# A change to a kernel

A Trainium2 kernel in raw Bass. Each change is traced through the code before it is run; then its result is given, and at the end why.

## The inputs

From the reference program:

~~~python
D_MODEL = 1024
BATCH = 1
SEQ = 512
DEPTH = 1
MEM_LEN = 256
EPS = 1e-6
POOL_WINDOWS = (2, 4, 8, 16)
POOL_GROUPS = len(POOL_WINDOWS)
POOL_GROUP_DIM = D_MODEL // 8
POOL_WIDTH = POOL_GROUPS * POOL_GROUP_DIM
MAX_WINDOW = max(POOL_WINDOWS)
SWA_HEAD_DIM = 64
SWA_HEADS = D_MODEL // SWA_HEAD_DIM
SWA_KV_HEADS = 2
SWA_GROUP = SWA_HEADS // SWA_KV_HEADS
SWA_WIDTH = SWA_HEADS * SWA_HEAD_DIM
SWA_KV_WIDTH = SWA_KV_HEADS * SWA_HEAD_DIM
WINDOW = 128
BLOCK = 128
ROPE_THETA = 10000.0
MEM_HEADS = 4
MEM_HEAD_DIM = D_MODEL // 8
MEM_WIDTH = MEM_HEADS * MEM_HEAD_DIM
N_BRANCHES = 3
IN_WIDTH = POOL_WIDTH + SWA_WIDTH + 2 * SWA_KV_WIDTH + MEM_WIDTH + N_BRANCHES * D_MODEL
PEER_HEADS = 8
N_KEYS = 128
N_EXPERTS = N_KEYS * N_KEYS
PEER_KEY_DIM = 256
PEER_HALF = PEER_KEY_DIM // 2
PEER_TOPK = 16
PEER_CHUNK = 128
NEG_INF = -1e30
kernel_name = "hybrid_pool_swa_mem_peer_block"
_drawn_inputs = setup_inputs
def setup_inputs(seed: int = 0) -> dict:
    key = jax.random.key(seed)
    ks = jax.random.split(key, 24)
    L, D = DEPTH, D_MODEL
    nrm = jax.random.normal
    x = nrm(ks[0], (BATCH, SEQ, D), jnp.float32)
    mem = nrm(ks[1], (BATCH, MEM_LEN, D), jnp.float32)
    positions = (jnp.arange(SEQ, dtype=jnp.int32)[None, :]
                 + jax.random.randint(ks[2], (BATCH, 1), 0, 1024, dtype=jnp.int32))
    return {
        "x": x,
        "mem": mem,
        "positions": positions,
        "norm1_g": 1.0 + 0.05 * nrm(ks[3], (L, D), jnp.float32),
        "mem_norm_g": 1.0 + 0.05 * nrm(ks[4], (L, D), jnp.float32),
        "w_in": nrm(ks[5], (L, D, IN_WIDTH), jnp.float32) * D ** -0.5,
        "w_pool": nrm(ks[6], (L, POOL_GROUPS, POOL_GROUP_DIM, POOL_GROUP_DIM), jnp.float32) * POOL_GROUP_DIM ** -0.5,
        "pool_scale": 1.0 + 0.1 * nrm(ks[7], (L, POOL_WIDTH), jnp.float32),
        "attn_sinks": 0.5 * nrm(ks[8], (L, SWA_HEADS), jnp.float32),
        "w_mem_kv": nrm(ks[9], (L, D, 2 * MEM_WIDTH), jnp.float32) * D ** -0.5,
        "w_branch_pool": nrm(ks[10], (L, POOL_WIDTH, D), jnp.float32) * POOL_WIDTH ** -0.5,
        "w_branch_swa": nrm(ks[11], (L, SWA_WIDTH, D), jnp.float32) * SWA_WIDTH ** -0.5,
        "w_branch_mem": nrm(ks[12], (L, MEM_WIDTH, D), jnp.float32) * MEM_WIDTH ** -0.5,
        "w_out": nrm(ks[13], (L, D, D), jnp.float32) * D ** -0.5,
        "norm2_g": 1.0 + 0.05 * nrm(ks[14], (L, D), jnp.float32),
        "peer_w_q": nrm(ks[15], (L, D, PEER_HEADS * PEER_KEY_DIM), jnp.float32) * D ** -0.5,
        "peer_sub_keys": nrm(ks[16], (L, PEER_HEADS, 2, N_KEYS, PEER_HALF), jnp.float32) * PEER_HALF ** -0.5,
        "peer_u": nrm(ks[17], (L, N_EXPERTS, D), jnp.float32) * D ** -0.5,
        "peer_v": nrm(ks[18], (L, N_EXPERTS, D), jnp.float32) * 0.5,
        "final_norm_g": 1.0 + 0.05 * nrm(ks[19], (D,), jnp.float32),
    }
def setup_inputs(seed=0):
    import zlib
    import numpy as np
    out = dict(_drawn_inputs(seed))
    spreads = {}
    factors = {'mem_norm_g': 3.722, 'attn_sinks': 8.0}
    for name, (base, spread) in spreads.items():
        noise = np.random.default_rng([zlib.crc32(name.encode()), seed]).standard_normal(out[name].shape)
        drawn = base * np.exp(spread * noise) if base else spread * noise
        out[name] = __import__('jax').numpy.asarray(drawn.astype(out[name].dtype))
    for name, factor in factors.items():
        out[name] = (out[name] * factor).astype(out[name].dtype)
    return out
~~~

## The kernel

This version passes the check below. Parts that the changes do not touch are left out, as marked.

~~~python
import math
from contextlib import ExitStack
import concourse.bass as bass
import numpy as np
from concourse import mybir
T, D, P = 512, 1024, 128
TT, KC = T // P, D // P
M = 256
MT = M // P
TD = T - P
DENSE = slice(P, T)
HEAD, WINDOW = 64, 128
POOL_WINDOWS = (2, 4, 8, 16)
PAD = max(POOL_WINDOWS)
# ... lines 15 to 17 left out
NI = NEXP // P
# ... lines 19 to 21 left out
S_K, S_V, S_VM = 0, 1, 10
S_POOL, S_KM = (2, 3, 5, 7), (4, 6, 8, 9)
POOL_BANK, KM_BANK, VM_BANK = (0, 1, 0, 1), (2, 3, 2, 0), (3, 4)
K_BANK, V_BANK, ROW_BANK = 4, 5, 7
X_PIECES = ((0, 1), (1, 2), (2, 4), (4, 6), (6, 8))
S_Q, S_QM, S_GATE = 14, 22, 26
GATE_CHUNKS = 5
GATE_BANKS, BRANCH_BANKS = (0, 2, 3), (1, 5, 4)
S_OUT = S_GATE + GATE_CHUNKS * KC
S_PQ = S_OUT + KC
S_U = S_PQ + 2 * PEER_H
S_EV = S_U + NI
# ... lines 34 to 40 stand in the diff
I_TAIL = NI - I_PLAIN - I_GATES
TOK_I = TD // I_GATES
STAGE_T = 48
BLOCKS = TD // STAGE_T
PER = STAGE_T // TOK_I
GROUP = 8
SMALLS = 3
QUARTERED = 28
# ... lines 49 to 71 left out
def build(nc, dram, out):
# ... lines 73 to 75 left out
    with ExitStack() as ctx:
# ... lines 77 to 80 left out
        class Place:
            def __init__(self, at):
                self.at = at
            def __call__(self, name, shape, dt=f32):
                size = int(np.prod(shape)) * (2 if dt == f16 else 4)
                line = 512 if size % 512 == 0 else 64
                at = (arena_at + self.at + line - 1) // line * line
# ... lines 88 to 93 left out
        hT_hi = keep("hT_hi", [KC, T], f32r)
        hT_lo = keep("hT_lo", [KC, T], f32r)
        raw = keep("raw", [RAW, D])
        w_hi = keep("w_hi", [2, D], f32r)
        w_lo = keep("w_lo", [2, D], f32r)
# ... lines 99 to 101 left out
        xrow = until("xrow", [T])
# ... lines 103 to 106 left out
        gains = keep("gains", [3, KC])
        pscale = keep("pscale", [4])
        sinks = keep("sinks", [16])
        freq = keep("freq", [2])
# ... lines 111 to 129 left out
        mem_sb = s("mem_sb", [MT, D])
        memT = s("memT", [KC, M])
        memT_hi = s("memT_hi", [KC, M], f32r)
        memT_lo = s("memT_lo", [KC, M], f32r)
        xT = s("xT", [KC, T])
        squares = s("squares", [D])
# ... lines 136 to 141 stand in the diff
        sinT = a("sinT", [T])
        mask = a("mask", [2, 2 * WINDOW])
        kdup = a("kdup", [2, WINDOW + T])
        v_sb = a("v_sb", [2, TT, HEAD])
        kmT = a("kmT", [4, M])
        vm = a("vm", [MT, T])
        pos_i = Place(a.at)("pos_i", [T], i32)
        vT = Place(a.at + 4 * T)("vT", [T])
        qr = a("qr", [2, T])
        swp = a("swp", [T])
        k_rot = Place(a.at)("k_rot", [T])
# ... lines 153 to 161 left out
        ub = p("ub", [PAD + T])
        sA = p("sA", [PAD + T])
        sB = p("sB", [PAD + T])
        rcnt = p("rcnt", [4, PAD])
# ... lines 166 to 213 left out
        bank = [both01[:, 0:512], both01[:, 512:1024]]
# ... lines 215 to 217 left out
        def sem(name):
            return ctx.enter_context(nc.semaphore(name))
        raw_loaded = [sem(f"raw_loaded{i}") for i in range(RAW)]
        hi_ready, lo_ready, chunk_used = sem("hi_ready"), sem("lo_ready"), sem("chunk_used")
        value_lo_ready = sem("value_lo_ready")
        proj_read = sem("proj_read")
        mem_loaded, gains_loaded, small_loaded = sem("mem_loaded"), sem("gains_loaded"), sem("small_loaded")
        x_loaded = [sem(f"x_loaded{t}") for t in range(TT)]
        consts = sem("consts")
        pool_step, dve_step, act_step = sem("pool_step"), sem("dve_step"), sem("act_step")
        eps_set = sem("eps_set")
# ... lines 229 to 235 stand in the diff
        memT_hi_ready = sem("memT_hi_ready")
        row_spread, row_turned, row_read = sem("row_spread"), sem("row_turned"), sem("row_read")
        scales_ready, gate_scaled, tables_ready = sem("scales_ready"), sem("gate_scaled"), sem("tables_ready")
        turned = sem("turned")
        turned_hi, turned_lo = sem("turned_hi"), sem("turned_lo")
        vm_read = sem("vm_read")
        angles, sines = sem("angles"), sem("sines")
        swapped, rotated = sem("swapped"), sem("rotated")
        k_ready, v_ready, v_turned = sem("k_ready"), sem("v_ready"), sem("v_turned")
        pooled, mixed = sem("pooled"), sem("mixed")
# ... lines 246 to 278 left out
        def _(sp):
            stream = dram["stream"]
            a_rows = dram["a"]
            g_rows = dram["g"]
            def load(n, slot, fresh=False, value=None):
                if value is not None:
                    sp.wait_ge(value_lo_ready, value)
                elif not fresh:
                    sp.wait_ge(lo_ready, n - RAW + 1)
                sp.dma_start(raw[:, slot, :], stream[bass.ds(n, 1), :, :].rearrange("n p c -> p (n c)")
                             ).then_inc(raw_loaded[slot], 16)
            def load_x(t):
                sp.dma_start(x_sb[:, t, :], dram["x"][t * P:(t + 1) * P, :]).then_inc(x_loaded[t], 16)
            for i, (k0, k1) in enumerate(X_PIECES):
# ... lines 293 to 318 stand in the diff
            sp.dma_start(gain2[:, :], dram["gain2"].broadcast_to([P, D])).then_inc(gain2_loaded, 16)
            sp.wait_ge(gate_scaled, 3 * KC)
            sp.dma_start(subkeys[:, :, :], dram["subkeys"]).then_inc(subkeys_loaded, 16)
            with sp.Fori(S_OUT // RAW * RAW + 2 * RAW, first_u - RAW + 1, RAW) as n0:
                for k in range(RAW):
                    load(n0 + k, k)
            def store_g(block, half, piece):
                q = NI // GROUP // 4
                rows = slice(piece * q * GROUP, (piece + 1) * q * GROUP)
# ... lines 328 to 334 left out
            def gate_block(b0, half, first=False):
                for k in range(PER):
                    at = I_PLAIN + half * PER + k
                    load(b0 * PER + (first_u + at), (first_u + at) % RAW)
                    if not first:
                        if k == 0:
                            sp.wait_ge(gate_read, b0 * (2 * PER) + (half * 2 * PER + 2))
# ... lines 342 to 348 left out
            def reload_a(j0, dj, fresh=False):
                slot = dj % 4
                if not fresh:
                    sp.wait_ge(weighted, j0 * 2 + (2 * dj - 6))
# ... lines 353 to 355 left out
            def reload_g(group, slot, done=None):
                if done is not None:
                    sp.wait_ge(weighted, done)
# ... lines 359 to 361 left out
            for k in range(I_TAIL):
                at = I_PLAIN + I_GATES + k
                early = first_u + at - RAW + 1 - S_EV
                load(first_u + at, (first_u + at) % RAW, value=early if early > 0 else None)
                if k == 0:
                    sp.wait_ge(gate_read, BLOCKS * 2 * PER + 2)
                if k < 4:
                    store_g(BLOCKS - 1, 1, k)
                if k == I_TAIL - 12:
                    for half in range(2):
                        sp.wait_ge(g_stored[half], 16 * 4 * BLOCKS // 2)
                    reload_g(0, 0)
                    for j in range(2):
                        sp.wait_ge(a_stored[j], 32)
                if k >= I_TAIL - 10 and k % 2 == 0 and k < I_TAIL - 2:
                    reload_a(0, (k - I_TAIL + 10) // 2, fresh=True)
            for parity in range(2):
                sp.wait_ge(a_stored[parity], 16 * NI // 4)
            sp.dma_start(gfin[:, :], dram["gfin"].broadcast_to([P, D])).then_inc(gfin_loaded, 16)
# ... lines 381 to 403 left out
            for t in range(TT):
                sp.wait_ge(final_ready, t + 1)
                sp.dma_start(out[t * P:(t + 1) * P, :], x_sb[:, t, :]).then_inc(out_stored, 16)
            sp.wait_ge(out_stored, 16 * TT)
        @block.gpsimd
        def _(pool):
            step = Steps(pool, pool_step)
            step(pool.memset(ident[:, :], 0.0))
            pool.affine_select(out=ident[:, :], in_=ident[:, :], compare_op=ALU.not_equal, fill=1.0,
                               base=0, pattern=[[-1, P]], channel_multiplier=1).then_inc(consts, 1)
# ... lines 414 to 425 left out
            pool.iota(rcnt[:, :, :], pattern=[[0, 4], [1, PAD]], base=1, channel_multiplier=0,
                      allow_small_or_imprecise_dtypes=True).then_inc(consts, 1)
            def low(n, k, pieces=1):
                pool.wait_ge(hi_ready, n + 1)
                for at in range(0, D, D // pieces):
                    cols = slice(at, at + D // pieces)
# ... lines 432 to 438 stand in the diff
                for k in range(RAW):
                    low(n0 + k, k)
            for n in range(S_U // RAW * RAW, S_U):
                low(n, n)
            table = dram["stream"].rearrange("n p c -> (n p) c")
# ... lines 444 to 459 left out
        def _(pe):
            passes = ((w_hi, 0), (w_hi, 1), (w_lo, 0))
            def chunk(n):
                pe.wait_ge(lo_ready, n + 1)
            def product(dst, slot, rhs, k0=0, k1=KC, r0=0, used=True, before=None):
# ... lines 465 to 470 left out
                if used:
                    last.then_inc(chunk_used, 1)
                return last
            def dense_product(dst, n, slot):
                pe.wait_ge(hi_ready, n + 1)
# ... lines 476 to 479 left out
                pe.wait_ge(lo_ready, n + 1)
# ... lines 481 to 483 left out
                last.then_inc(chunk_used, 1)
            hT = (hT_hi, hT_lo)
            mem_parts = (memT_hi, memT_lo)
            yT = (yT_hi, yT_lo)
            def project(n, rn, rhs, cols=T, strict=False, before=None):
                chunk(n)
                if strict:
                    pe.wait_ge(proj_read, rn)
                elif rn >= 2:
                    pe.wait_ge(proj_read, rn - 1)
                product(bank[0 if strict else rn % 2][:, 0:cols], n % 2, rhs, before=before)
            def split_ready(k):
                pe.wait_ge(turned_lo, k + 1)
# ... lines 497 to 520 stand in the diff
                if h == 0:
                    pe.wait_ge(memT_ready, KC)
                front_project(S_KM[h], bank[KM_BANK[h]][:, 0:M], mem_parts,
                              free=0 if h < 2 else (R_KM[0] if h == 2 else R_POOL[2]) + 1)
            def memory_value_part(q):
                pe.wait_ge(hi_ready, S_VM + q + 1)
                if q == 0:
                    pe.wait_ge(proj_read, R_KM[1] + 1)
                for low_m, w in ((0, w_hi), (1, w_hi), (0, w_lo)):
                    if w is w_lo:
                        pe.wait_ge(lo_ready, S_VM + q + 1)
                    for k in range(2):
                        for m in range(MT):
                            last = pe.matmul(bank[VM_BANK[m]][:, :], mem_parts[low_m][:, 2 * q + k, m * P:(m + 1) * P],
                                             w[:, q % 2, k * T:(k + 1) * T],
                                             start=(q == 0 and k == 0 and low_m == 0 and w is w_hi),
                                             stop=(q == 3 and k == 1 and w is w_lo))
                last.then_inc(chunk_used, 1)
            def turn_rows(first, count):
                pe.wait_ge(row_spread, first + count)
                if first > 0:
                    pe.wait_ge(row_read, 1)
                for t in range(count):
                    last = pe.transpose(bank[ROW_BANK][:, t * P:(t + 1) * P], wide_rstd[:, first + t, :], ident[:, :])
                last.then_inc(row_turned, 1)
            def turn_values():
                pe.wait_ge(proj_read, R_V + 1)
                for t in range(TT):
                    last = pe.transpose(bank[V_BANK][:, t * P:(t + 1) * P], vT[:, t * P:(t + 1) * P], ident[:, :])
                last.then_inc(v_turned, 1)
            def mix(gi):
                pe.wait_ge(pooled, gi + 1)
                if gi >= 2:
# ... lines 554 to 563 stand in the diff
            memory_keys(0)
            mix(0)
            pool_inputs(2)
            turn_rows(TT, MT)
            memory_keys(1)
            pe.wait_ge(row_read, 2)
            mix(1)
            pool_inputs(3)
            mix(2)
            memory_keys(2)
# ... lines 574 to 584 stand in the diff
                    pe.wait_ge(proj_read, rn)
                    if swaps is not None:
                        pe.wait_ge(swapped, swaps)
                for k in range(k0, k1):
                    for wi, (w, low) in enumerate(passes):
                        last = pe.matmul(bank[0][:, :], w[:, n % 2, k * P:(k + 1) * P], hT[low][:, k, :],
                                         start=(k == 0 and wi == 0), stop=(k == KC - 1 and wi == 2))
                if k1 == KC:
                    last.then_inc(chunk_used, 1)
# ... lines 594 to 790 left out
            def experts(i0, di):
                n, rn = S_U + di, R_U + di
                pe.wait_ge(proj_read, rn - 1 + i0)
# ... lines 794 to 806 left out
            with pe.Fori(0, I_GATES - 2 + 1, 2) as i0:
                for di in range(2):
                    experts(i0 + I_PLAIN, di)
                    for b in range(2):
# ... lines 811 to 813 left out
                        for tk in range(TOK_I // 2):
                            at = b * (TOK_I // 2) + tk
# ... lines 816 to 828 left out
            def weigh(i0, di, first=False):
                n, slot = S_EV + di, di % 2
                assert S_EV % 2 == 0
                pe.wait_ge(hi_ready, n + i0 + 1)
                pe.wait_ge(weighted_hi, i0 + (di + 1))
                for t in range(1, TT):
                    if first and t == TT - 1:
                        pe.wait_ge(proj_read, R_U + NI)
# ... lines 837 to 843 left out
                last.then_inc(chunk_used, 1)
            def weigh_tile(i, t, ready=False):
                if not ready:
                    pe.wait_ge(hi_ready, S_EV + i + 1)
# ... lines 848 to 862 left out
            weigh_tile(NI - 1, 1).then_inc(summed, 1)
            weigh_tile(NI - 1, 2, ready=True).then_inc(summed, 1)
            weigh_tile(NI - 2, 3, ready=True).then_inc(chunk_used, 1)
            weigh_tile(NI - 1, 3, ready=True).then_inc(chunk_used, 1)
        @block.scalar
# ... lines 868 to 876 stand in the diff
                if base >= 2:
                    act.wait_ge(chunk_used, loop + (base - 1))
                act.activation(w_hi[:, base % 2, :], raw[:, slot, :], ACT.Copy).then_inc(hi_ready, 1)
            act.wait_ge(eps_set, 1)
            step(act.activation(std[:, 7:8], eps[:, :], ACT.Sqrt))
            def input_high(k):
                piece = next(i for i, (k0, k1) in enumerate(X_PIECES) if k0 <= k < k1)
                act.wait_ge(xT_loaded[piece], 16)
                act.activation(hT_hi[:, k, :], xT[:, k, :], ACT.Copy,
                               scale=gains[:, 0, k:k + 1]).then_inc(xT_hi_ready, 1)
            def deviation(dst, src, t, col):
                step(act.activation(dst, src[:, t, :], ACT.Square, accum_out=ssum[:, col:col + 1]))
                act.activation(std[:, col:col + 1], ssum[:, col:col + 1], ACT.Sqrt, scale=1.0 / D,
                               bias=eps[:, :]).then_inc(std_ready, 1)
# ... lines 891 to 911 stand in the diff
                step(act.activation(squares[:, :], mem_sb[:, m, :], ACT.Square, accum_out=ssum[:, m:m + 1]))
            act.activation(std[:, 0:MT], ssum[:, 0:MT], ACT.Sqrt, scale=1.0 / D,
                           bias=eps[:, :]).then_inc(std_ready, 1)
            def turn_high(gain, base, k):
# ... lines 916 to 924 stand in the diff
                    act.wait_ge(rotated, j)
                b = K_BANK if j == 0 else rn % 2 if j < 3 else 0
                for qd in range(4):
                    last = act.activation(swp[32 * qd:32 * qd + 32, :],
# ... lines 929 to 935 stand in the diff
                    for h in range(2):
                        last = act.activation(kdup[h * HEAD:(h + 1) * HEAD, kv, WINDOW:],
                                              k_rot[kv * HEAD:(kv + 1) * HEAD, :], ACT.Copy)
                last.then_inc(k_ready, 1)
            def place_values():
                act.wait_ge(v_turned, 1)
                vb = bank[V_BANK][:, :].rearrange("p (t c) -> p t c", t=TT)
                for kv in range(2):
                    last = act.activation(v_sb[:, kv, :, :], vb[:, :, kv * HEAD:(kv + 1) * HEAD], ACT.Copy)
                last.then_inc(v_ready, 1)
            def mix_high(gi):
                act.wait_ge(mixed, gi + 1)
                act.activation(yT_hi[:, gi, :], bank[6 + gi % 2][:, :], ACT.Copy,
                               scale=pscale[:, gi:gi + 1]).then_inc(y_hi, 1)
            def memory_values_out():
                act.wait_ge(row_spread, TT + MT)
                act.wait_ge(chunk_used, S_VM + 4)
# ... lines 953 to 977 stand in the diff
                else:
                    act.wait_ge(chunk_used, S_Q + n + 2)
                    act.activation(qr[:, (n + 1) % 2, :], bank[0][:, :], ACT.Copy).then_inc(proj_read, 1)
            def turn_probs(count, made, first_n=0):
                for n in range(first_n, count):
# ... lines 983 to 985 left out
                    act.activation(probT[:, n % 2, :].rearrange(blocks, h=2, f=2)[:, :, first:, :],
                                   bank[6 + n % 2][:, :].rearrange(blocks, h=2, f=2)[:, :, first:, :],
                                   ACT.Copy).then_inc(probT_read, 1)
            def outputs_high(row, made):
                act.wait_ge(attended, made)
                act.activation(yT_hi[:, row, :], bank[1][:, :], ACT.Copy).then_inc(y_hi, 1)
# ... lines 992 to 1027 left out
            for c in range(KC):
# ... lines 1029 to 1038 left out
                act.activation(mg_hi[:, c:c + 1, :], part[:, 0:1, :], ACT.Copy).then_inc(merged_hi, 1)
# ... lines 1040 to 1051 left out
            with act.Fori(0, 2 * PEER_H - 4 + 1, 4) as c0:
                for dc in range(4):
                    base = S_PQ + dc
                    act.wait_ge(chunk_used, base + 1 + c0)
                    split(base + 2, loop=c0)
                    act.activation(qs[:, dc % 2, :], bank[(R_PQ + dc) % 2][:, :], ACT.Copy).then_inc(proj_read, 1)
            def gelu(i0, di, j0):
                base = S_U + di
                split(base + 2, loop=i0)
                act.wait_ge(chunk_used, base + 1 + i0)
# ... lines 1062 to 1066 left out
                if di % 2:
                    at = di % 4 // 2
# ... lines 1069 to 1098 left out
            def weigh_high(i0, di):
                act.wait_ge(weighted, i0 + (di + 1))
                act.activation(wT_hi[:, di % 2, :], wf[:, di % 2, :], ACT.Copy).then_inc(weighted_hi, 1)
# ... lines 1102 to 1132 left out
        def _(dve):
# ... lines 1134 to 1139 left out
            def normalise(dst, src, t, col):
                dve.tensor_scalar(dst[:, t, :], src[:, t, :], rstd[:, col:col + 1], None, ALU.mult).then_inc(normed, 1)
# ... lines 1142 to 1148 left out
            def turn_low(gain, base, k):
                dve.wait_ge(turned_hi, base + k + 1)
                dve.scalar_tensor_tensor(out=hT_lo[:, k, :], in0=bank[k][:, :],
                                         scalar=gains[:, gain, k:k + 1], in1=hT_hi[:, k, :].bitcast(f32),
                                         op0=ALU.mult, op1=ALU.subtract).then_inc(turned_lo, 1)
            def whole_turns(quarter):
                step(dve.tensor_scalar(turns, ang, 1.0 / two_pi, quarter, ALU.mult, ALU.add))
                step(dve.tensor_scalar(turns, turns, magic, None, ALU.add))
                step(dve.tensor_scalar(turns, turns, -magic, None, ALU.add))
            def take_turns(dst):
                step(dve.scalar_tensor_tensor(out=posf, in0=turns, scalar=-c1, in1=ang, op0=ALU.mult, op1=ALU.add))
                step(dve.scalar_tensor_tensor(out=dst[:, :], in0=turns, scalar=-c2, in1=posf, op0=ALU.mult, op1=ALU.add))
                step(dve.scalar_tensor_tensor(out=posf, in0=turns, scalar=-c3, in1=dst[:, :], op0=ALU.mult, op1=ALU.add))
            def clamp_angle(dst, quarter, made):
                step(dve.tensor_scalar(turns, posf, quarter * two_pi, limit, ALU.add, ALU.min))
                dve.tensor_scalar(dst[:, :], turns, -limit, None, ALU.max).then_inc(angles, 1)
                dve.wait_ge(angles, made)
            def input_low(k):
                dve.wait_ge(xT_hi_ready, k + 1)
                dve.scalar_tensor_tensor(out=hT_lo[:, k, :], in0=xT[:, k, :], scalar=gains[:, 0, k:k + 1],
                                         in1=hT_hi[:, k, :].bitcast(f32), op0=ALU.mult,
                                         op1=ALU.subtract).then_inc(xT_lo_ready, 1)
# ... lines 1171 to 1173 left out
            def input_rstd(t):
                dve.wait_ge(std_ready, t + 1)
                step(dve.reciprocal(rstd[:, 2 + t:3 + t], std[:, 2 + t:3 + t]))
                spread_rstd(2 + t, t)
            def memory_rstd():
                dve.wait_ge(std_ready, TT + 1)
# ... lines 1180 to 1188 stand in the diff
                                         op1=ALU.subtract).then_inc(memT_ready, 1)
            for k in range(KC):
                input_low(k)
            dve.wait_ge(consts, 2)
            for gi, w in enumerate(POOL_WINDOWS):
                last = dve.tensor_scalar(rcnt[:, gi, :], rcnt[:, gi, :], float(w), None, ALU.min)
# ... lines 1195 to 1220 stand in the diff
            dve.wait_ge(small_loaded, 16 * SMALLS)
            def rotate_bank(j, rn, dst):
                dve.wait_ge(swapped, j + 1)
                b = K_BANK if j == 0 else rn % 2 if j < 3 else 0
                dve.tensor_tensor(dst, bank[b][:, :], cosT[:, :], ALU.mult).then_inc(proj_read, 1)
            def rotate(j, rn, dst, bank_done=False):
                if not bank_done:
                    rotate_bank(j, rn, dst)
                step(dve.tensor_tensor(swp[:, :], swp[:, :], sinT[:, :], ALU.mult))
                dve.tensor_tensor(dst, dst, swp[:, :], ALU.add).then_inc(rotated, 1)
            def scale_tables():
                dve.wait_ge(sines, 2)
                for table in (cosT, sinT):
                    dve.tensor_tensor(table[:, :], table[:, :], xrow[:, :], ALU.mult).then_inc(tables_ready, 1)
                dve.wait_ge(tables_ready, 2)
            def memory_keys_out(h):
                dve.wait_ge(chunk_used, S_KM[h] + 1)
                dve.tensor_tensor(kmT[:, h, :], bank[KM_BANK[h]][:, 0:M], mrow[:, :], ALU.mult).then_inc(proj_read, 1)
            def window(gi):
                dve.wait_ge(chunk_used, S_POOL[gi] + 1)
                if gi >= 1:
# ... lines 1242 to 1261 stand in the diff
                                         scalar=pscale[:, gi:gi + 1], in1=yT_hi[:, gi, :].bitcast(f32),
# ... lines 1263 to 1285 stand in the diff
                                  ALU.subtract).then_inc(y_lo, 1)
            for u in range(8):
                pr = prob[u % 2]
                turned_q = (2 + u, R_Q + u + 1, qr[:, (u + 1) % 2, :])
                if u >= 2:
                    dve.wait_ge(probT_done, 4 * (u - 1))
# ... lines 1292 to 1307 left out
                dve.tensor_tensor(sdiff[:, :].rearrange("p (n h) -> p n h", h=2), snk,
                                  mcap[:, :].rearrange("p (n h) -> p n h", h=2), ALU.subtract).then_inc(capped, 1)
                if u < 7:
                    dve.wait_ge(proj_read, R_Q + u + 2)
                    rotate(*turned_q, bank_done=True)
                for j in range(2):
                    cols = slice(4 * j, 4 * j + 4)
# ... lines 1315 to 1343 left out
            with dve.Fori(0, KC) as c:
                step.value, step.made = c * per_turn + first_step, 0
                for q, b in enumerate(GATE_BANKS):
                    dve.wait_ge(chunk_used, c * GATE_CHUNKS + (S_GATE + q + 1))
                    dve.tensor_tensor(sg[:, q, :], bank[b][:, :], xrow[:, :], ALU.mult).then_inc(gate_scaled, 1)
                dve.wait_ge(gated, c * 3 + 6)
                dve.wait_ge(chunk_used, c * GATE_CHUNKS + (S_GATE + GATE_CHUNKS))
# ... lines 1351 to 1354 left out
                dve.tensor_tensor(part[:, 0, :], part[:, 0, :], part[:, 1, :], ALU.add).then_inc(merged, 1)
                dve.wait_ge(merged_hi, c + 1)
                dve.tensor_tensor(mg_lo[:, bass.ds(c, 1), :], part[:, 0:1, :],
                                  mg_hi[:, bass.ds(c, 1), :].bitcast(f32), ALU.subtract).then_inc(merged_lo, 1)
# ... lines 1359 to 1361 left out
            def add_input(t):
                if t < TT - 1:
                    dve.wait_ge(summed, t + 1)
                else:
                    dve.wait_ge(chunk_used, S_PQ)
                for half in range(2):
                    cols = slice(half * 512, (half + 1) * 512)
# ... lines 1369 to 1586 left out
            def final_sum(t):
# ... lines 1588 to 1595 left out
                for half in range(2):
                    cols = slice(half * 512, (half + 1) * 512)
# ... lines 1598 to 1627 left out
def layout(inputs):
# ... lines 1629 to 1636 left out
    def cols(w, idx):
# ... lines 1638 to 1641 left out
    for gi in range(4):
# ... lines 1643 to 1659 left out
    stream = np.concatenate([np.stack(chunks), u, f("peer_v")[0].reshape(NI, P, D),
                             f("peer_u")[0].reshape(NI, P, D)], axis=0)
    assert stream.shape == (CHUNKS + NI, P, D)
    half = HEAD // 2
    inv = (10000.0 ** (-np.arange(half, dtype=np.float64) / half)).astype(np.float32)
    sign = np.where(np.arange(P) % HEAD < half, -1.0, 1.0).astype(np.float32)
    freq = np.stack([inv[np.arange(P) % half], sign], axis=1)
    gains = np.stack([f(n)[0].reshape(KC, P).T for n in ("norm1_g", "mem_norm_g", "norm2_g")], axis=1)
# ... lines 1668 to 1679 left out
def kernel(**inputs):
# ... lines 1681 to 1683 left out
    arrays, dram = {}, {}
    for name, a in layout(inputs).items():
        arrays[name] = np.ascontiguousarray(a)
        dram[name] = nc.dram_tensor(name, arrays[name].shape, mybir.dt.from_np(arrays[name].dtype),
                                    kind="ExternalInput").ap()
    for name, shape in (("a", (NI // 2, P, 2 * TD)),
                        ("g", (NI // GROUP, P, BLOCKS, GROUP * STAGE_T))):
        dram[name] = nc.dram_tensor(name + "_rows", shape, mybir.dt.float32, kind="Internal").ap()
# ... lines 1692 to 1695 left out
~~~

## The check

Each version is built for the chip and then run in the instruction-level simulator with its race detector on. The run must end, and the outputs must be finite and agree with the reference within bounds. A version can fail by a data race, a semaphore race, a deadlock, NaN or inf, wrong values, a read of memory that it has not written, or a refusal by the build. The simulator fills memory that was never written with NaN and refuses most reads of bytes that still belong to an earlier tile.

## Change 1, to the kernel above

~~~diff
--- before.py
+++ after.py
@@ -34,7 +34,7 @@
 CHUNKS = S_EV + NI
 RAW = 4
 Q_ORDER = [q // 2 + 4 * (q % 2) for q in range(8)]
-R_V, R_POOL, R_K, R_KM = 0, (1, 3, 5, 7), 2, (4, 6, 8, 9)
+R_V, R_POOL, R_K, R_KM = 0, (1, 2, 4, 7), 6, (3, 5, 8, 9)
 R_Q, R_QM, R_PQ, R_U = 10, 18, 22, 38
 I_PLAIN, I_GATES = 60, 48
 I_SPREAD = 2
@@ -136,6 +136,7 @@
         ones = s("ones", [P])
         wide_rstd = s("wide_rstd", [TT + MT, P])
         mrow = s("mrow", [M])
+        few = s("few", [PAD])
         assert s.at <= y.at
         a = Place(y.at)
         cosT = a("cosT", [T])
@@ -229,7 +230,7 @@
         std_ready = sem("std_ready")
         normed = sem("normed")
         xT_loaded = [sem(f"xT_loaded{i}") for i in range(len(X_PIECES))]
-        first_loaded, first_hi = sem("first_loaded"), sem("first_hi")
+        half_loaded, half_hi = sem("half_loaded"), sem("half_hi")
         angle_loaded, memT_loaded, subkeys_loaded = sem("angle_loaded"), sem("memT_loaded"), sem("subkeys_loaded")
         ones_set = sem("ones_set")
         xT_hi_ready, xT_lo_ready, memT_ready = sem("xT_hi_ready"), sem("xT_lo_ready"), sem("memT_ready")
@@ -293,26 +294,28 @@
                 sp.dma_start(xT[:, k0:k1, :], dram["xT"][:, k0:k1, :]).then_inc(xT_loaded[i], 16)
                 if i == 0:
                     sp.dma_start(gains[:, :, :], dram["gains"]).then_inc(gains_loaded, 16)
-            load(1, 1, fresh=True)
+            load_x(0)
+            load_x(1)
+            load(2, 2, fresh=True)
+            load_x(2)
+            load_x(3)
+            load(3, 3, fresh=True)
             sp.dma_start(freq[:, :], dram["freq"]).then_inc(angle_loaded, 16)
             sp.dma_start(pos_i[:, :], dram["positions"].broadcast_to([P, T])).then_inc(angle_loaded, 16)
-            load(2, 2, fresh=True)
-            load_x(0)
-            load_x(1)
-            load(3, 3, fresh=True)
-            load_x(2)
-            load_x(3)
             sp.dma_start(memT[:, :, :], dram["memT"]).then_inc(memT_loaded, 16)
-            for m in range(MT):
-                sp.dma_start(mem_sb[:, m, :], dram["mem"][m * P:(m + 1) * P, :]).then_inc(mem_loaded, 16)
             smalls = [(pscale[:, :], dram["pscale"]), (wpool[:, :, :], dram["wpool"]),
                       (sinks[:, :], dram["sinks"].broadcast_to([P, 16]))]
             assert len(smalls) == SMALLS
             for dst, src in smalls:
                 sp.dma_start(dst, src).then_inc(small_loaded, 16)
+            load(RAW, 0)
+            for m in range(MT):
+                sp.dma_start(mem_sb[:, m, :], dram["mem"][m * P:(m + 1) * P, :]).then_inc(mem_loaded, 16)
+            for n in range(RAW + 1, 2 * RAW):
+                load(n, n % RAW)
             first_u = S_U + AHEAD
             assert first_u % RAW == 0
-            with sp.Fori(RAW, S_OUT // RAW * RAW + RAW + 1, RAW) as n0:
+            with sp.Fori(2 * RAW, S_OUT // RAW * RAW + RAW + 1, RAW) as n0:
                 for k in range(RAW):
                     load(n0 + k, k)
             sp.wait_ge(chunk_used, S_OUT)
@@ -432,7 +435,23 @@
                     last = pool.tensor_tensor(w_lo[:, k % 2, cols], raw[:, k % RAW, cols],
                                               w_hi[:, k % 2, cols].bitcast(f32), ALU.subtract)
                 last.then_inc(lo_ready, 1)
-            with pool.Fori(0, QUARTERED - RAW + 1, RAW) as n0:
+            def low_half(n, half):
+                if half == 0:
+                    pool.wait_ge(half_hi, n + 1)
+                else:
+                    pool.wait_ge(hi_ready, n + 1)
+                for at in range(half * D // 2, (half + 1) * D // 2, D // 4):
+                    cols = slice(at, at + D // 4)
+                    last = pool.tensor_tensor(w_lo[:, n, cols], raw[:, n, cols], w_hi[:, n, cols].bitcast(f32),
+                                              ALU.subtract)
+                if half == 1:
+                    last.then_inc(lo_ready, 1)
+            for half in range(2):
+                for n in range(2):
+                    low_half(n, half)
+            for n in range(2, RAW):
+                low(n, n, pieces=4)
+            with pool.Fori(RAW, QUARTERED - RAW + 1, RAW) as n0:
                 for k in range(RAW):
                     low(n0 + k, k, pieces=4)
             with pool.Fori(QUARTERED, S_U // RAW * RAW - RAW + 1, RAW) as n0:
@@ -497,24 +516,34 @@
             def front_project(n, dst, rhs, free=0):
                 if free:
                     pe.wait_ge(proj_read, free)
-                if n > 0:
-                    pe.wait_ge(hi_ready, n + 1)
+                pe.wait_ge(hi_ready, n + 1)
                 for k in range(KC):
-                    if n == 0:
-                        if k == 0:
-                            pe.wait_ge(first_hi, 1)
-                        if k == KC // 2:
-                            pe.wait_ge(hi_ready, 1)
-                        pe.wait_ge(xT_hi_ready, k + 1)
                     pe.matmul(dst, w_hi[:, n % 2, k * P:(k + 1) * P], rhs[0][:, k, :], start=(k == 0), stop=False)
-                    if n == 0:
-                        pe.wait_ge(xT_lo_ready, k + 1)
                     pe.matmul(dst, w_hi[:, n % 2, k * P:(k + 1) * P], rhs[1][:, k, :], start=False, stop=False)
                 pe.wait_ge(lo_ready, n + 1)
                 for k in range(KC):
                     last = pe.matmul(dst, w_lo[:, n % 2, k * P:(k + 1) * P], rhs[0][:, k, :],
                                      start=False, stop=(k == KC - 1))
                 last.then_inc(chunk_used, 1)
+            def keys_and_values():
+                both_out = ((S_K, bank[K_BANK][:, :]), (S_V, bank[V_BANK][:, :]))
+                for k in range(KC):
+                    pe.wait_ge(xT_hi_ready, k + 1)
+                    for n, dst in both_out:
+                        if k == 0:
+                            pe.wait_ge(half_hi, n + 1)
+                        if k == KC // 2:
+                            pe.wait_ge(hi_ready, n + 1)
+                        pe.matmul(dst, w_hi[:, n, k * P:(k + 1) * P], hT_hi[:, k, :], start=(k == 0), stop=False)
+                    pe.wait_ge(xT_lo_ready, k + 1)
+                    for n, dst in both_out:
+                        pe.matmul(dst, w_hi[:, n, k * P:(k + 1) * P], hT_lo[:, k, :], start=False, stop=False)
+                for n, dst in both_out:
+                    pe.wait_ge(lo_ready, n + 1)
+                    for k in range(KC):
+                        last = pe.matmul(dst, w_lo[:, n, k * P:(k + 1) * P], hT_hi[:, k, :],
+                                         start=False, stop=(k == KC - 1))
+                    last.then_inc(chunk_used, 1)
             def pool_inputs(gi):
                 front_project(S_POOL[gi], bank[POOL_BANK[gi]][:, :], hT, free=0 if gi < 2 else R_POOL[gi - 2] + 1)
             def memory_keys(h):
@@ -554,10 +583,9 @@
                     pe.wait_ge(y_lo, gi - 1)
                 pe.matmul(bank[6 + gi % 2][:, :], wpool[:, gi, :], ub[:, PAD:], start=True,
                           stop=True).then_inc(mixed, 1)
-            front_project(S_K, bank[K_BANK][:, :], hT)
-            front_project(S_V, bank[V_BANK][:, :], hT)
+            pe.wait_ge(consts, 1)
+            keys_and_values()
             pool_inputs(0)
-            pe.wait_ge(consts, 1)
             turn_rows(0, TT)
             pool_inputs(1)
             turn_values()
@@ -574,11 +602,11 @@
             memory_keys(3)
             memory_value_part(0)
             memory_value_part(1)
-            mix(3)
             memory_value_part(2)
             memory_value_part(3)
             front_project(S_Q, bank[0][:, :], hT, free=R_Q)
-            project(S_Q + 1, R_Q + 1, hT)
+            mix(3)
+            front_project(S_Q + 1, bank[1][:, :], hT)
             def query_part(n, rn, swaps, k0, k1):
                 if k0 == 0:
                     chunk(n)
@@ -868,9 +896,10 @@
         def _(act):
             step = Steps(act, act_step)
             half_chunk = slice(0, D // 2), slice(D // 2, D)
-            for half, landed in enumerate((first_loaded, raw_loaded[0])):
-                act.dma_start(raw[:, 0, half_chunk[half]], dram["stream"][0, :, half_chunk[half]]
-                              ).then_inc(landed, 16)
+            for half in range(2):
+                for n in range(2):
+                    act.dma_start(raw[:, n, half_chunk[half]], dram["stream"][n, :, half_chunk[half]]
+                                  ).then_inc(raw_loaded[n] if half else half_loaded, 16)
             def split(base, loop=0):
                 slot = base % RAW
                 act.wait_ge(raw_loaded[slot], loop * (16 // RAW) + (base // RAW + 1) * 16)
@@ -891,21 +920,34 @@
             def x_deviation(t):
                 act.wait_ge(x_loaded[t], 16)
                 deviation(squares[:, :], x_sb, t, 2 + t)
-            act.wait_ge(first_loaded, 16)
-            act.activation(w_hi[:, 0, half_chunk[0]], raw[:, 0, half_chunk[0]], ACT.Copy).then_inc(first_hi, 1)
+            def half_split(n, half):
+                if half == 0:
+                    act.wait_ge(half_loaded, 16 * (n + 1))
+                else:
+                    act.wait_ge(raw_loaded[n], 16)
+                act.activation(w_hi[:, n, half_chunk[half]], raw[:, n, half_chunk[half]], ACT.Copy
+                               ).then_inc(hi_ready if half else half_hi, 1)
+            half_split(0, 0)
             act.wait_ge(gains_loaded, 16)
             input_high(0)
-            input_high(1)
-            act.wait_ge(raw_loaded[0], 16)
-            act.activation(w_hi[:, 0, half_chunk[1]], raw[:, 0, half_chunk[1]], ACT.Copy).then_inc(hi_ready, 1)
-            for k in range(2, KC):
+            half_split(1, 0)
+            for k in range(1, 4):
                 input_high(k)
-            split(1)
-            split(2)
+            half_split(0, 1)
+            half_split(1, 1)
+            for k in range(4, KC):
+                input_high(k)
             for t in range(TT):
                 x_deviation(t)
                 if t == 2:
-                    split(3)
+                    split(2)
+            split(3)
+            act.wait_ge(memT_loaded, 16)
+            for k in range(KC):
+                act.activation(memT_hi[:, k, :], memT[:, k, :], ACT.Copy,
+                               scale=gains[:, 1, k:k + 1]).then_inc(memT_hi_ready, 1)
+            act.wait_ge(row_turned, 1)
+            act.activation(xrow[:, :], bank[ROW_BANK][:, :], ACT.Copy).then_inc(row_read, 1)
             split(4)
             act.wait_ge(mem_loaded, 16 * MT)
             for m in range(MT):
@@ -916,9 +958,6 @@
                 act.wait_ge(turned, base + k + 1)
                 act.activation(hT_hi[:, k, :], bank[k][:, :], ACT.Copy,
                                scale=gains[:, gain, k:k + 1]).then_inc(turned_hi, 1)
-            act.wait_ge(angles, 2)
-            act.activation(cosT[:, :], cosT[:, :], ACT.Sin).then_inc(sines, 1)
-            act.activation(sinT[:, :], sinT[:, :], ACT.Sin, scale=freq[:, 1:2]).then_inc(sines, 1)
             def swap(j, rn, n):
                 act.wait_ge(chunk_used, n + 1)
                 if j >= 1:
@@ -929,7 +968,6 @@
                                           bank[b][32 * (qd ^ 1):32 * (qd ^ 1) + 32, :], ACT.Copy)
                 last.then_inc(swapped, 1)
             split(5)
-            swap(0, R_K, S_K)
             def double_keys():
                 act.wait_ge(rotated, 1)
                 for kv in range(2):
@@ -953,25 +991,31 @@
                 for m in range(MT):
                     last = act.activation(vm[:, m, :], bank[VM_BANK[m]][:, :], ACT.Copy, scale=rstd[:, m:m + 1])
                 last.then_inc(vm_read, 1)
+            place_values()
             split(6)
-            place_values()
             mix_high(0)
-            double_keys()
+            act.wait_ge(row_turned, 2)
+            act.activation(mrow[:, :], bank[ROW_BANK][:, 0:M], ACT.Copy).then_inc(row_read, 1)
+            swap(0, R_K, S_K)
             split(7)
+            act.wait_ge(angles, 2)
+            act.activation(cosT[:, :], cosT[:, :], ACT.Sin).then_inc(sines, 1)
+            act.activation(sinT[:, :], sinT[:, :], ACT.Sin, scale=freq[:, 1:2]).then_inc(sines, 1)
+            mix_high(1)
             split(8)
-            mix_high(1)
             split(9)
             mix_high(2)
             split(10)
             split(11)
+            double_keys()
             split(12)
             split(13)
-            mix_high(3)
             split(14)
             split(15)
             memory_values_out()
             split(S_Q + 2)
             swap(1, R_Q, S_Q)
+            mix_high(3)
             def next_q(n):
                 if n + 1 < 8:
                     swap(2 + n, R_Q + n + 1, S_Q + n + 1)
@@ -1180,9 +1224,7 @@
                 step(dve.reciprocal(rstd[:, 0:MT], std[:, 0:MT]))
                 for m in range(MT):
                     spread_rstd(m, TT + m)
-            def memory_split(k):
-                dve.tensor_scalar(memT_hi[:, k, :], memT[:, k, :], gains[:, 1, k:k + 1], None,
-                                  ALU.mult).then_inc(memT_hi_ready, 1)
+            def memory_low(k):
                 dve.wait_ge(memT_hi_ready, k + 1)
                 dve.scalar_tensor_tensor(out=memT_lo[:, k, :], in0=memT[:, k, :], scalar=gains[:, 1, k:k + 1],
                                          in1=memT_hi[:, k, :].bitcast(f32), op0=ALU.mult,
@@ -1195,26 +1237,18 @@
             step(last)
             step(dve.reciprocal(rcnt[:, :, :], rcnt[:, :, :]))
             dve.wait_ge(angle_loaded, 32)
+            input_rstd(0)
+            input_rstd(1)
             step(dve.tensor_copy(posf, pos_i[:, :]))
             step(dve.tensor_scalar(ang, posf, freq[:, 0:1], None, ALU.mult))
+            input_rstd(2)
             whole_turns(0.0)
-            take_turns(sinT)
-            input_rstd(0)
-            clamp_angle(sinT, 0.0, 1)
-            whole_turns(0.25)
-            input_rstd(1)
-            take_turns(cosT)
-            clamp_angle(cosT, 0.25, 2)
-            input_rstd(2)
             input_rstd(3)
             dve.wait_ge(row_spread, TT)
             dve.tensor_scalar(prs[:, :], rstd[:, 2:2 + TT], P ** -0.5, None, ALU.mult).then_inc(scales_ready, 1)
             dve.tensor_scalar(nrs[:, :], rstd[:, 2:2 + TT], -(P ** -0.5), None, ALU.mult).then_inc(scales_ready, 1)
-            dve.wait_ge(memT_loaded, 16)
             for k in range(KC):
-                memory_split(k)
-            dve.wait_ge(row_turned, 1)
-            dve.tensor_copy(xrow[:, :], bank[ROW_BANK][:, :]).then_inc(row_read, 1)
+                memory_low(k)
             dve.wait_ge(row_read, 1)
             dve.wait_ge(chunk_used, S_V + 1)
             dve.tensor_tensor(vT[:, :], bank[V_BANK][:, :], xrow[:, :], ALU.mult).then_inc(proj_read, 1)
@@ -1242,20 +1276,18 @@
                     dve.wait_ge(pooled, gi)
                 dve.tensor_tensor(sA[:, PAD:], bank[POOL_BANK[gi]][:, :], xrow[:, :], ALU.mult).then_inc(proj_read, 1)
                 dve.wait_ge(proj_read, R_POOL[gi] + 1)
-                if gi >= 1:
-                    dve.wait_ge(mixed, gi)
-                step(dve.tensor_scalar(ub[:, PAD:], sA[:, PAD:], -1.0, None, ALU.mult))
-                src, dst = sA, sB
-                for lv in range(gi + 1):
+                bufs = {0: (sA, sB), 1: (sA, sB, ub), 2: (sA, sB, ub, sB), 3: (sA, sB, ub, sB, ub)}[gi]
+                for lv, (src, dst) in enumerate(zip(bufs, bufs[1:])):
                     sh = 1 << lv
+                    if lv == 1:
+                        dve.wait_ge(mixed, gi)
                     step(dve.tensor_tensor(dst[:, PAD:], src[:, PAD:], src[:, PAD - sh:PAD + T - sh], ALU.add))
-                    src, dst = dst, src
-                w = POOL_WINDOWS[gi]
-                step(dve.tensor_tensor(dst[:, PAD:2 * PAD], src[:, PAD:2 * PAD], rcnt[:, gi, :], ALU.mult))
-                step(dve.scalar_tensor_tensor(out=ub[:, 2 * PAD:], in0=src[:, 2 * PAD:], scalar=1.0 / w,
-                                              in1=ub[:, 2 * PAD:], op0=ALU.mult, op1=ALU.add))
-                dve.tensor_tensor(ub[:, PAD:2 * PAD], dst[:, PAD:2 * PAD], ub[:, PAD:2 * PAD],
-                                  ALU.add).then_inc(pooled, 1)
+                src, w = bufs[-1], POOL_WINDOWS[gi]
+                step(dve.tensor_tensor(few[:, :], src[:, PAD:2 * PAD], rcnt[:, gi, :], ALU.mult))
+                dve.scalar_tensor_tensor(out=ub[:, 2 * PAD:], in0=src[:, 2 * PAD:], scalar=1.0 / w,
+                                         in1=sA[:, 2 * PAD:], op0=ALU.mult, op1=ALU.subtract)
+                dve.tensor_tensor(ub[:, PAD:2 * PAD], few[:, :], sA[:, PAD:2 * PAD],
+                                  ALU.subtract).then_inc(pooled, 1)
             def mix_low(gi):
                 dve.wait_ge(y_hi, gi + 1)
                 dve.scalar_tensor_tensor(out=yT_lo[:, gi, :], in0=bank[6 + gi % 2][:, :],
@@ -1263,23 +1295,26 @@
                                          op0=ALU.mult, op1=ALU.subtract).then_inc(y_lo, 1)
             window(0)
             memory_rstd()
-            scale_tables()
-            rotate(0, R_K, k_rot[:, :])
+            take_turns(sinT)
             window(1)
+            clamp_angle(sinT, 0.0, 1)
             mix_low(0)
-            dve.wait_ge(row_turned, 2)
-            dve.tensor_copy(mrow[:, :], bank[ROW_BANK][:, 0:M]).then_inc(row_read, 1)
             dve.wait_ge(row_read, 2)
             memory_keys_out(0)
+            whole_turns(0.25)
+            take_turns(cosT)
+            clamp_angle(cosT, 0.25, 2)
             window(2)
             memory_keys_out(1)
             mix_low(1)
+            scale_tables()
+            rotate(0, R_K, k_rot[:, :])
             window(3)
             memory_keys_out(2)
             mix_low(2)
             memory_keys_out(3)
+            rotate(1, R_Q, qr[:, 0, :])
             mix_low(3)
-            rotate(1, R_Q, qr[:, 0, :])
             def outputs_low(row, made):
                 dve.wait_ge(y_hi, made)
                 dve.tensor_tensor(yT_lo[:, row, :], bank[1][:, :], yT_hi[:, row, :].bitcast(f32),
~~~

### Trace

1. Inventory, in diff order.
 - Constants: `R_POOL = (1, 2, 4, 7)`, `R_K = 6`, `R_KM = (3, 5, 8, 9)`, all counts of `proj_read`.
 - New scratch `few`, [PAD] fp32, 64 bytes per partition.
 - Semaphores `half_loaded` and `half_hi` replace `first_loaded` and `first_hi`.
 - SP: the loads are reordered. Chunks 4 to 7 leave the Fori, and chunk 1 moves to the ACT queue.
 - Pool: `low_half` for chunks 0 and 1, then `low` for 2 and 3, and the Fori starts at 4.
 - PE: `keys_and_values` interleaves banks 4 and 5. `mix(3)` moves after query chunk 14, and chunk 15 uses `front_project`.
 - ACT: four half-chunk DMAs, `half_split`, memT high parts, `xrow` and `mrow` copies. The sines, `swap(0)`, `double_keys` and `mix_high` move.
 - DVE: `memory_low`, rewritten `window` buffers, the angle work spread out, and `rotate(0)` moved later.

2. Does the DVE order match the new numbers? `proj_read` is raised by vT (0), window(0) (1), window(1) (2), keys 0 (3), window(2) (4), keys 1 (5), `rotate(0)` (6), window(3) (7), keys 2 (8), keys 3 (9) and `rotate(1)` (10). Every constant agrees with its position, including `R_Q = 10`.

3. SP and Pool counts. Slot 0 gets chunk 4 through `load(RAW, 0)`, which waits `lo_ready` 1; chunks 5 to 7 wait 2, 3 and 4; the Fori then starts at 8 in slot 0. Pool gives one `lo_ready` per chunk: `low_half(0,1)` and `low_half(1,1)` make 2, chunks 2 and 3 make 4, and the Fori continues at 4. No chunk is skipped.

4. ACT loads. The loop over `half` and `n` issues, back to back on one queue, chunk 0 first half and chunk 1 first half, both with `.then_inc(... half_loaded, 16)`, and then the second halves on `raw_loaded[0]` and `raw_loaded[1]`. Nothing waits between the issues. `half_split(0, 0)` then runs `act.wait_ge(half_loaded, 16)` and reads `raw[:, 0, 0:512]`. Can that 16 come from anything but the first DMA?

5. The Trainium skill's page DMA: Bandwidth & Descriptors says a DMA raises its semaphore as up to 16 independent engine completions, that completion is not FIFO per issuing engine, and that two in-flight DMAs sharing one semaphore can fill each other's count. Here two DMAs can add 32 in all. With 15 completions of the first and one of the second, the value is 16 while one engine's partitions of chunk 0 have not landed. The separate semaphores in `x_loaded`, `xT_loaded` and `raw_loaded` avoid such an intermediate wait, and `angle_loaded` is waited only at its total, 32. The `half_loaded` wait for 16 is an intermediate value that different increments can meet. This is a fault. The wait of 32 for n = 1 is a total and is sound.

6. The removed code had `first_loaded` with only one DMA, so its wait for 16 was a total. The second halves use `raw_loaded[0]` and `raw_loaded[1]` at 16, one DMA each; `load(4, 0)` later raises slot 0 only after `lo_ready` 1, which follows the `hi_ready` of the second half. Those stand.

7. `keys_and_values`: at k = 0 it waits `half_hi` 1 for bank 4 and 2 for bank 5; at k = 4 it waits `hi_ready` 1 and 2. ACT supplies `half_hi` 1, `input_high(0)`, `half_hi` 2, inputs 1 to 3, `hi_ready` 1 and 2, then inputs 4 to 7. DVE's `input_low` follows each. The two accumulations sit in different banks, so each start clears only its own bank. No cycle appears.

8. PSUM bank 4 next. `K_BANK` is 4 and `VM_BANK` is (3, 4), so `memory_value_part(0)` overwrites bank 4 at m = 1. Its guard is `pe.wait_ge(proj_read, R_KM[1] + 1)`. It used to be 7, past the old K read at index 2. It is now 6, which keys 1 satisfy.

9. `rotate_bank(0)` reads bank 4 on DVE as the seventh increment, so it needs 7. Does another wait cover it? PE before the part has `memory_keys(3)` with `free` = `R_POOL[2] + 1` = 5, `mix(2)` with `y_lo` 1, and `hi_ready` 11. ACT's `split(10)` follows `swap(0)` and `mix_high(2)`, so the ACT read of bank 4 is ordered. `double_keys`, which waits `rotated`, comes only after `split(11)`. `mix(3)` is after all the value parts. After keys 1, DVE still has `mix_low(1)` and `scale_tables` before the read. Nothing orders it with the PE write: a second fault, a data race on bank 4. The PSUM page makes a TensorE write against a VectorE read in one bank and quadrant a collision.

10. `window`: gi = 2 uses sA, sB, ub, sB and so reads `ub[:, PAD-4:]`, and gi = 3 uses ub at lv 2 likewise. The left pad of `ub` must hold zero, and its clearing could only be in the left-out Pool lines 414 to 425. This stays undetermined. The wait `mixed` gi at lv 1 precedes the first write of `ub`; gi = 0 writes `ub` only at the end, before any mix reads it. `few` is written with a step before it is read.

11. Deadlock. `window(1)` needs `mixed` 1, which `mix(0)` gives after `memory_keys(0)`, needing `hi_ready` 5 from `split(4)` (which needs three chunks used). `window(2)` needs `mixed` 2, and `mix(1)` needs `row_read` 2, which ACT gives after `mix_high(0)` and `row_turned` 2. `mix_high(1)` waits behind `angles` 2, and DVE makes those before `window(2)`. `window(3)` needs `mixed` 3, from `mix(2)`, which needs `pooled` 3 and `y_lo` 1. No cycle is found. The locations of `turns` and `posf` are left out, so their survival across window(1) is not judged.

12. Weighing. Two faults follow from printed lines. The shared `half_loaded` is met at ACT's first wait, at the very start, whatever the later schedule. The bank 4 race comes much later, near the value chunks. The earlier one is a wait that two unordered increments can meet, so a semaphore race is the expected first failure; a data race is the main alternative, should DMAs on one queue be treated as ordered. Passing is unlikely.

Verdict before the run: it fails with a semaphore race (chance of passing: 3 in 100).

### Result

The version failed with a semaphore race.

~~~text
SemaphoreRace: Activation (I-4969) waits for semaphore $128 half_loaded >= 16, which can be met by Activation (I-4961) (incremented it to 16) and also by Activation (I-4962) (incremented it to 32): on hardware the wait may pass after either.
~~~

## Trying a fix

Step 5 found this fault: I-4961 and I-4962 are the two first-half DMAs on `half_loaded`, and I-4969 is `half_split(0, 0)` waiting for 16. Here each of the two DMAs gets its own semaphore. Step 9's bank 4 race is mended too: `memory_value_part(0)` must wait for `R_K + 1`.

~~~diff
--- before.py
+++ after.py
@@ -231,5 +231,5 @@
         normed = sem("normed")
         xT_loaded = [sem(f"xT_loaded{i}") for i in range(len(X_PIECES))]
-        half_loaded, half_hi = sem("half_loaded"), sem("half_hi")
+        half_loaded, half_hi = [sem(f"half_loaded{n}") for n in range(2)], sem("half_hi")
         angle_loaded, memT_loaded, subkeys_loaded = sem("angle_loaded"), sem("memT_loaded"), sem("subkeys_loaded")
         ones_set = sem("ones_set")
@@ -555,5 +555,5 @@
                 pe.wait_ge(hi_ready, S_VM + q + 1)
                 if q == 0:
-                    pe.wait_ge(proj_read, R_KM[1] + 1)
+                    pe.wait_ge(proj_read, max(R_K, R_KM[1]) + 1)
                 for low_m, w in ((0, w_hi), (1, w_hi), (0, w_lo)):
                     if w is w_lo:
@@ -900,5 +900,5 @@
                 for n in range(2):
                     act.dma_start(raw[:, n, half_chunk[half]], dram["stream"][n, :, half_chunk[half]]
-                                  ).then_inc(raw_loaded[n] if half else half_loaded, 16)
+                                  ).then_inc(raw_loaded[n] if half else half_loaded[n], 16)
             def split(base, loop=0):
                 slot = base % RAW
@@ -923,5 +923,5 @@
             def half_split(n, half):
                 if half == 0:
-                    act.wait_ge(half_loaded, 16 * (n + 1))
+                    act.wait_ge(half_loaded[n], 16)
                 else:
                     act.wait_ge(raw_loaded[n], 16)
~~~

Each `half_loaded` wait now meets one DMA's total. The value chunks wait for `proj_read` 7, which covers keys 1 on bank 3 and `rotate(0)` on bank 4. `rotate(0)` needs only `swapped` 1 and the sines, both ahead of those chunks, so no cycle is added. One more semaphore is spent. The left-out homes of `turns` and `posf` and the clearing of the left pad of `ub` stay the main risk. Chance of passing: 77 in 100.

The patched version passed the check.

The pass confirms the two repairs together; neither was tested alone, and the patched version was not run on a chip. The patch cures the `half_loaded` fault and keeps the half-chunk loads. The wait for 7 also holds back the first bank 3 matmul, which needs only 6; the bank 4 matmul that follows it needs 7. The forecast's "needs only `swapped` 1 and the sines" is false: in DVE order `rotate(0)` also follows `memory_keys_out(1)` and `mix_low(1)`, with waits for `chunk_used` 7 and `y_hi` 2.

## Why change 1 failed

The deciding rule is the one that step 5 takes from the DMA page of the Trainium skill: a wait proves that the DMAs that it counts have landed only if no other DMA in flight can help to fill that count.

On a chip, by the same page, the `ACT.Copy` into `w_hi[:, 0, ...]` could read bytes of `raw` that have not landed. Before the change `first_loaded` had one DMA, so its wait for 16 was a total.

The trace in hindsight. The trace's verdict was right, and step 5 decided it.

Step 12 is false where it says "ACT's first wait": `act.wait_ge(eps_set, 1)` stands ahead of `half_split(0, 0)`; the wait is still early.

Steps 8 and 9 recount correctly, and the patched version closes the gap with `max(R_K, R_KM[1]) + 1`. No run shown reported that race, so it rests on the code.

Step 10 says too much where the clearing of the `ub` pad "could only be in the left-out Pool lines 414 to 425": lines 1134 to 1139 of the DVE block, among others, are left out too. That pad and the placement of `turns` and `posf` rest on unprinted lines; only the pass of the patched version in the simulator supports them.

To carry over. When a change makes two in-flight DMAs raise one semaphore, check every wait below their combined total; give each DMA its own semaphore, wait only for the total, or order the later DMA after the wait or after the earlier DMA's completion. When read counts are renumbered, recheck each bank-reuse guard against the last reader's new number.
